# A change to a kernel

A Trainium2 kernel in raw Bass. Each change is traced through the code before it is run; then its result is given, and at the end why.

## The inputs

From the reference program:

~~~python
D_MODEL = 1024
BATCH = 1
SEQ = 256
DEPTH = 2
N_A_LAYERS = DEPTH // 2
N_B_LAYERS = DEPTH - N_A_LAYERS
A_HEADS = 4
A_QK_DIM = D_MODEL // 2 // A_HEADS
A_V_DIM = D_MODEL // A_HEADS
A_CHUNK = 64
GATE_SOFTCAP = 15.0
A_IN_DIM = 2 * A_HEADS * A_QK_DIM + 2 * A_HEADS * A_V_DIM + 2 * A_HEADS
B_GROUPS = ((128, 1), (512, 4), (2048, 16))
N_GROUPS = len(B_GROUPS)
B_HEAD_DIM = 64
B_HEADS = D_MODEL // B_HEAD_DIM
B_BLOCK = 128
REL_BUCKETS = 32
REL_MAX_DIST = 2048
D_FF = 2816
CONV_WIDTH = 3
EPS = 1e-6
kernel_name = "yoco_mlstm_dilated_attn_convffn"
_drawn_inputs = setup_inputs
def setup_inputs(seed: int = 0) -> dict:
    key = jax.random.key(seed)
    ks = jax.random.split(key, 20)
    f32 = jnp.float32
    nrm = lambda k, s, sc: jax.random.normal(k, s, f32) * sc
    att_w = N_GROUPS * B_HEADS * B_HEAD_DIM
    return {
        "x": nrm(ks[0], (BATCH, SEQ, D_MODEL), 1.0),
        "a_norm_g": 1.0 + nrm(ks[1], (N_A_LAYERS, D_MODEL), 0.02),
        "a_w_in": nrm(ks[2], (N_A_LAYERS, D_MODEL, A_IN_DIM), D_MODEL ** -0.5),
        "a_b_if": jnp.concatenate([nrm(ks[3], (N_A_LAYERS, A_HEADS), 0.1),
                                   3.0 + 3.0 * jax.random.uniform(ks[4], (N_A_LAYERS, A_HEADS), f32)], axis=-1),
        "a_hnorm_g": 1.0 + nrm(ks[5], (N_A_LAYERS, A_HEADS, A_V_DIM), 0.02),
        "a_w_out": nrm(ks[6], (N_A_LAYERS, A_HEADS * A_V_DIM, D_MODEL), (A_HEADS * A_V_DIM) ** -0.5),
        "kv_norm_g": 1.0 + nrm(ks[7], (D_MODEL,), 0.02),
        "w_kv": nrm(ks[8], (D_MODEL, 2 * att_w), D_MODEL ** -0.5),
        "b_norm_g": 1.0 + nrm(ks[9], (N_B_LAYERS, D_MODEL), 0.02),
        "b_w_q": nrm(ks[10], (N_B_LAYERS, D_MODEL, att_w), D_MODEL ** -0.5),
        "b_w_out": nrm(ks[11], (N_B_LAYERS, B_HEADS * B_HEAD_DIM, D_MODEL), (B_HEADS * B_HEAD_DIM) ** -0.5),
        "rel_bias": nrm(ks[12], (REL_BUCKETS, N_GROUPS * B_HEADS), 0.5),
        "f_norm_g": 1.0 + nrm(ks[13], (DEPTH, D_MODEL), 0.02),
        "f_w_up": nrm(ks[14], (DEPTH, D_MODEL, 2 * D_FF), D_MODEL ** -0.5),
        "f_conv_w": nrm(ks[15], (DEPTH, CONV_WIDTH, 2 * D_FF), CONV_WIDTH ** -0.5),
        "f_conv_b": nrm(ks[16], (DEPTH, 2 * D_FF), 0.01),
        "f_w_down": nrm(ks[17], (DEPTH, D_FF, D_MODEL), D_FF ** -0.5),
        "final_norm_g": 1.0 + nrm(ks[18], (D_MODEL,), 0.02),
    }
def setup_inputs(seed=0):
    import zlib
    import numpy as np
    out = dict(_drawn_inputs(seed))
    spreads = {}
    factors = {'a_hnorm_g': 4.619,
     'kv_norm_g': 8.0,
     'b_norm_g': 8.0,
     'f_norm_g': 2.861,
     'f_conv_b': 5.929,
     'final_norm_g': 2.901}
    for name, (base, spread) in spreads.items():
        noise = np.random.default_rng([zlib.crc32(name.encode()), seed]).standard_normal(out[name].shape)
        drawn = base * np.exp(spread * noise) if base else spread * noise
        out[name] = __import__('jax').numpy.asarray(drawn.astype(out[name].dtype))
    for name, factor in factors.items():
        out[name] = (out[name] * factor).astype(out[name].dtype)
    return out
~~~

## The kernel

This version passes the check below. Parts that the changes do not touch are left out, as marked.

~~~python
from contextlib import ExitStack
import concourse.bass as bass
import numpy as np
from concourse import mybir
P = 128
D = 1024
S = 256
KD = D // P
NT = S // P
CW = 256
SLOT = KD * CW
RING = 3
AH, DK, DV = 4, 128, 256
FF = 2816
KF = FF // P
PAIRS = FF // CW
NG, BH, DH = 3, 16, 64
HB = CW // DH
NHB = BH // HB
EPS = 1e-6
CAP = 15.0
BUCKETS, MAXD = 32, 2048
GROUPS = ((128, 1), (512, 4), (2048, 16))
DIST = 384
MASKED = -1e30
DOWN_K = ((0, 8), (8, 16), (16, 22))
U_IN, U_AOUT = 0, 12
U_UP0, U_DOWN0 = 16, 38
U_QKV, U_BOUT = 50, 86
U_UP1, U_DOWN1 = 90, 112
U_END = 124
T_IN, T_AOUT = U_IN, U_AOUT
T_UP0, T_DOWN0 = 16, 38
T_QKV, T_BOUT = 42, 78
T_UP1, T_DOWN1 = 82, 104
E_UP0, E_QKV, E_UP1, E_END = 24, 68, 140, 184
WARM = 18
PIECE = 2
SHARE = 7
OB0, OB1 = ((4, 5), (0, 1), (2, 3), (4, 5)), ((0, 1), (2, 3), (4, 5), (0, 1))
HEAD_K = 6
Y_POOL = 5
FB = (2, 3, 0, 1)
V_A, V_KV, V_B, V_F0, V_F1, V_FIN, V_HN = range(0, 56, 8)
V_CONV = 56
V_END = V_CONV + 2 * 4 * 2 * KF
BODY = (("q", 1), ("k", 1), ("q", 2), ("k", 2), ("v", 0), ("v", 1), ("v", 2), ("q", 0), ("k", 0))
U_BODY = 52
F32 = mybir.dt.float32
F32R = mybir.dt.float32r
ALU = mybir.AluOpType
ACT = mybir.ActivationFunctionType
def distance_tables():
    dist = 255 - np.arange(DIST)
    exact = BUCKETS // 2
    d = np.maximum(dist, 0)
    ratio = np.log(np.maximum(d, 1) / exact) / np.log(MAXD / exact)
    large = np.minimum(exact + (ratio * (BUCKETS - exact)).astype(np.int64), BUCKETS - 1)
    bucket = np.where(d < exact, d, large)
    onehot = (bucket[None, :] == np.arange(BUCKETS)[:, None]).astype(np.float32)
    mask = np.stack([np.where((dist >= 0) & (dist % dil == 0) & (dist <= win), 0.0, MASKED)
                     for win, dil in GROUPS]).astype(np.float32)
    group = np.repeat(np.eye(NG, dtype=np.float32), BH, axis=1)
    return onehot, mask, group
def build(nc, xT, vectors, b_if, a_w_in, a_w_out, w_kv, b_w_q, b_w_out, rel_bias, f_w_up,
          f_w_down, onehot, mask, group, out):
    ctx = ExitStack()
    with ctx:
        sems = {}
        def sem(name):
            sems[name] = ctx.enter_context(nc.semaphore(name))
            return sems[name]
        at = [(int(nc.sbuf_base) + 63) // 64 * 64]
        def place(name, shape, dt=F32, arena=None):
            cur = at if arena is None else arena
            n = 4
            for s in shape[1:]:
                n *= s
            t = nc.alloc_sbuf_tensor_at(name, shape, dt, offset=cur[0])
            cur[0] += (n + 63) // 64 * 64
            return t
# ... lines 82 to 84 left out
        X = place("X", [P, KD, S])
# ... lines 86 to 128 left out
        EE = place("EE", [P, AH, 384], F32, ar)
        SD = place("SD", [P, AH, 384], F32, ar)
        EB = place("EB", [P, AH, S], F32, ar)
# ... lines 132 to 139 left out
        QT = place("QT", [P, NG, 2, S], F32, ar)
        KT = place("KT", [P, NG, 2, S], F32, ar)
# ... lines 142 to 146 left out
        SB = place("SB", [P, 2, NG * S], F32, ar)
# ... lines 148 to 152 left out
        carry = place("carry", [P, 2], F32, ar)
        assert ar[0] <= nc.sbuf_usable_end, ar[0]
        ar = [base]
        Y = place("Y", [P, KD, S], F32, ar)
        assert at[0] <= nc.sbuf_usable_end
        bank = [ctx.enter_context(nc.psum_tensor(f"bank{b}", [P, 512], F32)) for b in range(3)]
        two = [ctx.enter_context(nc.psum_tensor(f"banks{b}", [P, 1024], F32)) for b in (34, 56)]
        bank += [two[0][:, 0:512], two[0][:, 512:1024], two[1][:, 0:512], two[1][:, 512:1024]]
        bank.append(ctx.enter_context(nc.psum_tensor("bank7", [P, 512], F32)))
        gb = bank[7][:, :].rearrange("p (c t) -> p c t", c=2)
        hb_ = bank[6][:, :].rearrange("p (c t) -> p c t", c=2)
        def sq(q):
            return sqf[:, :] if q == 8 * 5 - 1 else bank[6 + q % 2][:, 0:S]
        bvd = nc.dram_tensor("bias_by_distance", (NG * BH, DIST), F32, kind="Internal")
        raw_in = [sem(f"raw_in{s}") for s in range(RING)]
# ... lines 168 to 199 left out
        hss_done, hroot_done, hrs_done = sem("hss_done"), sem("hroot_done"), sem("hrs_done")
        sig_done, hn_done, hg_done = sem("sig_done"), sem("hn_done"), sem("hg_done")
        mhi_done, mlo_done = sem("mhi_done"), sem("mlo_done")
        t1_done, cA_done, cB_done = sem("t1_done"), sem("cA_done"), sem("cB_done")
        silu_done, mul_done = sem("silu_done"), sem("mul_done")
        hhi_done, hlo_done = sem("hhi_done"), sem("hlo_done")
        sc_done, smax_done, nmx_done = sem("sc_done"), sem("smax_done"), sem("nmx_done")
        exp_done, linv_done, p_done = sem("exp_done"), sem("linv_done"), sem("p_done")
        tr_done, pthi_done, ptlo_done = sem("tr_done"), sem("pthi_done"), sem("ptlo_done")
        vhi_done, pv_done = sem("vhi_done"), sem("pv_done")
        ahi_done, alo_done = sem("ahi_done"), sem("alo_done")
        yg_done = sem("yg_done")
        yn_done, yp_done = sem("yn_done"), sem("yp_done")
        block = ctx.enter_context(nc.Block())
        def rnd(n, i=0, step=0):
            return n // RING + i * (step // RING) if step else n // RING
        def ge(eng, s, v):
            if not (isinstance(v, int) and v <= 0):
                eng.wait_ge(s, v)
        def col(c):
            return vcols[:, c:c + 1]
        def head_out(hb, h, part):
            rows = slice((h % 2) * DH, (h % 2 + 1) * DH)
            dst = aTs[rows, bass.ds(hb * 2 + h // 2, 1), part, :]\
                .rearrange("p a (b t) -> p (a b) t", b=NT)
            src = bank[(7, 4)[h // 2]][rows, (h % 2) * S:(h % 2 + 1) * S]\
                .rearrange("p (b t) -> p b t", b=NT)[:, :, ::-1]
            return dst, src
        def n_v(n):
            last, j = divmod(n - U_BODY, 27)
            return last * 18 + 2 * (j - 4)
        def in_bank(t):
            return 5 if t == 3 else t % 3
        def qkv_bank(u, c, prologue):
            return 5 if prologue and 2 * u + c == 3 else (2 * u + c) % 3
        def conv_col(layer, tap, ch):
            return vcols[:, bass.ds(ch + (V_CONV + (4 * layer + tap) * 2 * KF), 1)]
        @block.sync
        def _(sp):
            def load(n, i, step, src, nk):
                s = n % RING
                if n >= RING:
                    sp.wait_ge(lo_done[s], rnd(n, i, step))
                sp.dma_start(raw[s][:, 0:nk * CW].rearrange("p (k c) -> p k c", c=CW),
                             src).then_inc(raw_in[s], 16)
            def cols(w, c):
                return w.rearrange("(k p) n -> p k n", p=P)[:, :, bass.ds(c, CW)]
            w_in = a_w_in[0]
            for half in range(2):
                ks = slice(4 * half, 4 * half + 4)
                sp.dma_start(X[:, ks, :], xT[:, ks, :]).then_inc(x_in[half], 16)
                sp.dma_start(raw[0][:, half * SLOT // 2:(half + 1) * SLOT // 2]
                             .rearrange("p (k c) -> p k c", c=CW), cols(w_in, 0)[:, ks, :])\
                    .then_inc(raw_in[0] if half else first_in[0], 16)
            for half in range(2):
                ks = slice(4 * half, 4 * half + 4)
                sp.dma_start(raw[1][:, half * SLOT // 2:(half + 1) * SLOT // 2]
                             .rearrange("p (k c) -> p k c", c=CW), cols(w_in, CW)[:, ks, :])\
# ... lines 258 to 266 left out
                def pair(n, i, step, p):
                    load(n, i, step, cols(w, p * CW), KD)
                    load(n + 1, i, step, cols(w, p * CW + FF), KD)
# ... lines 270 to 279 left out
            def block_unit(n, i, step, hb, kind, g):
                w = b_w_q[0] if kind == "q" else w_kv
                load(n, i, step, cols(w, hb * CW + (g + NG * (kind == "v")) * D), KD)
# ... lines 283 to 319 left out
            def lo(n, i=0, step=0, k0=0):
                s = n % RING
                pool.wait_ge(hi_done[s], rnd(n, i, step) + 1)
                for ka in range(k0 - k0 % PIECE, KD, PIECE):
                    kb, ka = ka + PIECE, max(ka, k0)
                    o = g.tensor_tensor(wlo[s][:, ka:kb, :], raw[s][:, ka * CW:kb * CW]
                                        .rearrange("p (k c) -> p k c", c=CW),
                                        whi[s][:, ka:kb, :].bitcast(F32), ALU.subtract)
                o.then_inc(lo_done[s], 1)
# ... lines 329 to 347 left out
        def _(act):
            a = nc.scalar
            def hi(n, i=0, step=0, k0=0, k1=KD):
                s = n % RING
                act.wait_ge(raw_in[s], (rnd(n, i, step) + 1) * 16)
                if n >= RING:
                    act.wait_ge(w_used[s], rnd(n, i, step))
                o = a.activation(whi[s][:, k0:k1, :], raw[s][:, k0 * CW:k1 * CW]
                                 .rearrange("p (k c) -> p k c", c=CW), ACT.Copy)
                if k1 == KD:
                    o.then_inc(hi_done[s], 1)
            def gained(k, sets):
                for dst, gain in sets:
                    a.activation(dst[:, bass.ds(k, 1), 0, :], X[:, bass.ds(k, 1), :], ACT.Copy,
                                 scale=vcols[:, bass.ds(k + gain, 1)]).then_inc(xhi_done, 1)
            def squared(k, q):
                a.activation(sq(q), X[:, bass.ds(k, 1), :].rearrange("p a t -> p (a t)"),
                             ACT.Square).then_inc(sq_done, 1)
            def post(k, q, sets, i=0, dq=0):
                act.wait_ge(x_new, q + i * dq + (1 - KD))
                act.wait_ge(acc_done, q + i * dq - 1)
                gained(k, sets)
                squared(k, q)
            def warm_root():
                a.activation(wroot[:, :], epsc[:, :], ACT.Sqrt).then_inc(warm, 1)
            def root_of(s, width, b):
                act.wait_ge(ss_done, s + 1)
                if s:
                    act.wait_ge(rstd_done, s)
                a.activation(rstd[:, 0:width], bank[b][:, 0:width], ACT.Sqrt, bias=epsc[:, 0:1],
                             scale=1.0 / D).then_inc(root_done, 1)
            def gate(k):
                act.wait_ge(ev_done, 16 + k + 1)
                a.activation(sig[:, k, :], sig[:, k, :], ACT.Sigmoid).then_inc(sig_done, 1)
            def m_hi(k):
                act.wait_ge(hg_done, k + 1)
                a.activation(xsB[:, k, 0, :], hm[:, k // 2, k % 2, :], ACT.Copy)\
                    .then_inc(mhi_done, 1)
# ... lines 386 to 478 left out
            def projected(u0, q0, sets):
                hi(u0 + 3)
                for u in range(4):
                    if u == 3:
                        for c in range(2):
                            act.wait_ge(x_new, q0 + 6 + c + (1 - KD))
                            gained(6 + c, sets)
                        for c in range(2):
                            act.wait_ge(acc_done, q0 + 6 + c - 1)
                            squared(6 + c, q0 + 6 + c)
                        warm_root()
                    else:
                        for c in range(2):
                            post(2 * u + c, q0 + 2 * u + c, sets)
                    for n in ((4,), (5,), (), (6,))[u]:
                        hi(u0 + n)
            projected(U_AOUT, 8, ((xsA, V_F0),))
            def ffn(layer, u_up, e_up, u_down, q0, sets, s):
                f0, p0 = 4 * PAIRS * layer, PAIRS * layer
                def first_tap(p, j):
                    g, c = divmod(j, 2)
                    act.wait_ge(ev_done, 4 * p + (e_up + j + 1))
                    ge(act, mul_done if g else silu_done, p + p0)
                    ch = p * 2 + (KF * g + c)
                    a.activation(cb[:, j, :], bank[FB[j]][:, 0:S], ACT.Identity,
                                 scale=conv_col(layer, 2, ch), bias=conv_col(layer, 3, ch))\
                        .then_inc(t1_done, 1)
                def h_hi(p):
                    act.wait_ge(mul_done, p + (p0 + 1))
                    a.activation(hs[:, bass.ds(p * 2, 2), 0, :], hb_, ACT.Copy)\
                        .then_inc(hhi_done, 1)
                def pair(n, p, i, step, first):
# ... lines 511 to 522 left out
                    first_tap(p, 3)
                pair(u_up, 0, 0, 0, True)
                with act.Fori(0, 3) as i:
                    for j in range(3):
# ... lines 527 to 544 left out
            def block(i, step, last):
                n0 = U_BODY + (27 if last else 0)
                hb = NHB - 1 if last else i
                def load_bias(h):
                    src = bass.AP(bvd, (hb * HB + h) * DIST, [[1, P], [BH * DIST, NG], [1, S]])
                    act.dma_start(Bi[:, h % 2, :, :], src).then_inc(bi_in[h], 16)
                def soft(s):
                    h, tt = divmod(s, 2)
                    w = NG * P * (1 + tt)
                    act.wait_ge(nmx_done, hb * 8 + (s + 1))
                    a.activation(SB[:, s % 2, 0:w], SB[:, s % 2, 0:w], ACT.Exp,
                                 bias=nmx[:, s:s + 1], accum_out=lsum[:, s:s + 1])\
                        .then_inc(exp_done, 1)
                def v_hi(j, c):
                    if c:
                        act.wait_ge(w_used[(n0 + j) % RING], rnd(n0 + j, i, step) + 1)
                    else:
                        act.wait_ge(tile_done, hb * 9 + (T_QKV + 2 + j + 1))
                    a.activation(Vh[:, c, BODY[j][1], :], bank[(2 * (2 + j) + c) % 3][:, 0:S],
                                 ACT.Copy, scale=rstd[:, S + c:S + c + 1]).then_inc(vhi_done, 1)
                def p_hi(s):
                    h, tt = divmod(s, 2)
                    act.wait_ge(tr_done, hb * 8 + (s + 1))
                    a.activation(PTh[:, h, :, tt:2 * tt + 1, :],
                                 two[1][:, 0:NG * (1 + tt) * P]
                                 .rearrange("p (g b q) -> p g b q", g=NG, b=1 + tt), ACT.Copy)\
                        .then_inc(pthi_done, 1)
                def a_hi(h):
                    act.wait_ge(pv_done, hb * 2 + (h // 2 + 1))
                    a.activation(*head_out(hb, h, 0), ACT.Copy).then_inc(ahi_done, 1)
                act.wait_ge(bv_out, 16)
                load_bias(0)
                load_bias(1)
                for j in range(4):
                    hi(n0 + j + 3, i, step)
                soft(0)
                for m in range(7):
                    if m < 6:
                        v_hi(4 + m // 2, m % 2)
                    soft(m + 1)
                    if m in (0, 2):
                        load_bias(m // 2 + 2)
                    p_hi(m)
                    if m:
                        h0 = (m + 1) % 2 * (KD // 2)
                        hi(n0 + 4 + (m - 1) // 2 + 3, i, step, h0, h0 + KD // 2)
                if not last:
                    hi(n0 + 7 + 3, i, step)
# ... lines 593 to 603 left out
            with act.Fori(0, NHB - 1) as i:
                block(i, 9, False)
            block(0, 0, True)
            projected(U_BOUT, 24, ((xsB, V_F1),))
            ffn(1, U_UP1, E_UP1, U_DOWN1, 32, (), 3)
# ... lines 609 to 613 left out
        def _(dve):
            v = nc.vector
            def lo(n, i=0, step=0, k0=0, k1=KD):
                if n % RING or n >= U_END:
                    return
                dve.wait_ge(hi_done[0], rnd(n, i, step) + 1)
                o = v.tensor_tensor(wlo[0][:, k0:k1, :],
                                    raw[0][:, k0 * CW:k1 * CW].rearrange("p (k c) -> p k c", c=CW),
                                    whi[0][:, k0:k1, :].bitcast(F32), ALU.subtract)
                if k1 == KD:
                    o.then_inc(lo_done[0], 1)
            def acc_clear(q):
                if q:
                    dve.wait_ge(ss_done, q // 8)
                v.memset(acc[:, :], 0.0).then_inc(acc_zero, 1)
                dve.wait_ge(acc_zero, q // 8 + 1)
            def gained(k, x0, sets, i=0, dq=0):
                for m, (dst, gain) in enumerate(sets):
                    dve.wait_ge(xhi_done, x0 + m + 1 + i * (dq * len(sets)))
                    v.scalar_tensor_tensor(dst[:, bass.ds(k, 1), 1, :], X[:, bass.ds(k, 1), :],
                                           vcols[:, bass.ds(k + gain, 1)],
                                           dst[:, bass.ds(k, 1), 0, :].bitcast(F32),
                                           ALU.mult, ALU.subtract).then_inc(xlo_done, 1)
            def added(q, i=0, dq=0):
                dve.wait_ge(sq_done, q + i * dq + 1)
                ge(dve, acc_done, q + i * dq)
                v.tensor_tensor(acc[:, :], acc[:, :], sq(q), ALU.add)\
                    .then_inc(acc_done, 1)
            def post(k, q, x0, sets, i=0, dq=0):
                gained(k, x0, sets, i, dq)
                if q < 8 * 5 - 1:
                    added(q, i, dq)
            def gated(k):
                dve.wait_ge(sig_done, k + 1)
                dve.wait_ge(hn_done, k // 2 + 1)
                hk = hm[:, k // 2, k % 2, :]
                v.scalar_tensor_tensor(hk, hk, col(V_HN + k), sig[:, k, :], ALU.mult, ALU.mult)\
                    .then_inc(hg_done, 1)
            def m_lo(k):
                dve.wait_ge(mhi_done, k + 1)
                v.tensor_tensor(xsB[:, k, 1, :], hm[:, k // 2, k % 2, :],
                                xsB[:, k, 0, :].bitcast(F32), ALU.subtract).then_inc(mlo_done, 1)
            def rstd_of(s, width):
                dve.wait_ge(root_done, s + 1)
                v.reciprocal(rstd[:, 0:width], rstd[:, 0:width]).then_inc(rstd_done, 1)
                dve.wait_ge(rstd_done, s + 1)
            def complete(c, m, n, i=0, step=0):
                if c:
                    dve.wait_ge(w_used[n % RING], rnd(n, i, step) + 1)
                else:
                    dve.wait_ge(tile_done, m + 1)
            def residual(k, c, m, n, b, i=0, step=0):
                complete(c, m, n, i, step)
                xk = X[:, bass.ds(k, 1), :].rearrange("p a t -> p (a t)")
                v.tensor_tensor(xk, xk, bank[b][:, 0:S], ALU.add).then_inc(x_new, 1)
# ... lines 669 to 695 left out
            def head_done(h):
                dve.wait_ge(den_abs, h + 1)
                v.tensor_tensor(den[:, h, :], den[:, h, :], EB[:, h, :], ALU.max)\
                    .then_inc(dmax_done, 1)
                dve.wait_ge(dmax_done, h + 1)
                v.reciprocal(den[:, h, :], den[:, h, :]).then_inc(dinv_done, 1)
                dve.wait_ge(dinv_done, h + 1)
                dve.wait_ge(num_done, h + 1)
                v.tensor_tensor(hm[:, h, :, :],
                                bank[3 + h][:, :].rearrange("p (c t) -> p c t", c=2),
                                den[:, h:h + 1, :].to_broadcast([P, 2, S]), ALU.mult)\
                    .then_inc(hm_done, 1)
            def head_normed(h):
                dve.wait_ge(hroot_done, h // 2 + 1)
                v.reciprocal(hrs[:, h, :], hroot[:, h, :]).then_inc(hrs_done, 1)
                dve.wait_ge(hrs_done, h + 1)
                v.tensor_tensor(hm[:, h, :, :], hm[:, h, :, :],
                                hrs[:, h:h + 1, :].to_broadcast([P, 2, S]), ALU.mult)\
                    .then_inc(hn_done, 1)
# ... lines 715 to 797 left out
            for k in (4, 6):
# ... lines 799 to 801 left out
                m_lo(k + 1)
            def outproj(u0, t0, q0, x0, sets, banks):
                acc_clear(q0)
                for u in range(4):
                    for c in range(2):
                        residual(2 * u + c, c, t0 + u, u0 + u, banks[u][c])
                    if u == 1:
                        lo(u0 + 3)
                        lo(u0 + 4)
                    for c in range(2):
                        dve.wait_ge(x_new, q0 + 2 * u + c + 1 - KD)
                        post(2 * u + c, q0 + 2 * u + c, x0 + 2 * u + c, sets)
            outproj(U_AOUT, T_AOUT, 8, 8, ((xsA, V_F0),), OB0)
            def ffn(layer, u_up, t_up, u_down, t_down, q0, x0, sets, s):
                f0, p0 = 4 * PAIRS * layer, PAIRS * layer
                def scaled(p, j, n, i, step):
                    g, c = divmod(j, 2)
                    complete(c, p * 2 + (t_up + g), n + g, i, step)
                    u = bank[FB[j]][:, 0:S]
                    v.tensor_tensor(u, u, rstd[:, 0:S], ALU.mult).then_inc(ev_done, 1)
                def taps(p, j):
                    g, c = divmod(j, 2)
                    dve.wait_ge(t1_done, 4 * p + (f0 + j + 1))
                    v.scalar_tensor_tensor(cb[:, j, 1:S], bank[FB[j]][:, 0:S - 1],
                                           conv_col(layer, 1, p * 2 + (KF * g + c)),
                                           cb[:, j, 1:S], ALU.mult, ALU.add).then_inc(cA_done, 1)
                    dve.wait_ge(cA_done, 4 * p + (f0 + j + 1))
                    v.scalar_tensor_tensor(cb[:, j, 2:S], bank[FB[j]][:, 0:S - 2],
                                           conv_col(layer, 0, p * 2 + (KF * g + c)),
                                           cb[:, j, 2:S], ALU.mult, ALU.add).then_inc(cB_done, 1)
                def product(p):
                    dve.wait_ge(silu_done, p + (p0 + 1))
                    dve.wait_ge(cB_done, 4 * p + (f0 + 4))
                    v.tensor_tensor(hb_, gb, cb[:, 2:4, :], ALU.mult).then_inc(mul_done, 1)
                def h_lo(p):
                    dve.wait_ge(hhi_done, p + (p0 + 1))
                    v.tensor_tensor(hs[:, bass.ds(2 * p, 2), 1, :], hb_,
                                    hs[:, bass.ds(2 * p, 2), 0, :].bitcast(F32), ALU.subtract)\
                        .then_inc(hlo_done, 1)
                def pair(n, p, i, step, first):
# ... lines 842 to 856 left out
                    taps(p, 2)
                pair(u_up, 0, 0, 0, True)
                with dve.Fori(0, 3) as i:
                    for j in range(3):
# ... lines 861 to 880 left out
                with dve.Fori(0, 3) as i:
                    column(i, u_down, i, 3, False)
                column(3, u_down + 9, 0, 0, True)
            dve.wait_ge(bv_out, 16)
            ffn(0, U_UP0, T_UP0, U_DOWN0, T_DOWN0, 16, 16, ((xsA, V_KV), (xsB, V_B)), 1)
            def block(i, step, last):
                n0 = U_BODY + (27 if last else 0)
                hb = NHB - 1 if last else i
                def evac(j, c):
                    if j < 7 or not last:
                        read_qkv(n0 + j, i, step, hb * 9 + (2 + j), 2 + j, c, *BODY[j])
                def biased(s):
                    h, tt = divmod(s, 2)
                    w = P * (1 + tt)
                    dve.wait_ge(sc_done, hb * 8 + (s + 1))
                    if tt == 0:
                        dve.wait_ge(bi_in[h], hb * 16 + 16)
                    if s >= 2:
                        dve.wait_ge(tr_done, hb * 8 + (s - 1))
                    v.memset(carry[:, s % 2:s % 2 + 1], 0.0)
                    bb = Bi[:, h % 2, :, :] if tt else Bi[:, h % 2, :, P:S]
                    v.tensor_tensor_reduce(
                        out=SB[:, s % 2, 0:NG * w].rearrange("p (g f) -> p g f", g=NG),
                        in0=two[0][:, 0:NG * w].rearrange("p (g f) -> p g f", g=NG), in1=bb,
                        scale=1.0, scalar=-3e38, op0=ALU.add, op1=ALU.max,
                        accum_out=mxx[:, s:s + 1]).then_inc(smax_done, 1)
                    dve.wait_ge(smax_done, hb * 8 + (s + 1))
                    v.tensor_scalar(nmx[:, s:s + 1], mxx[:, s:s + 1], -1.0, None, ALU.mult)\
                        .then_inc(nmx_done, 1)
                def normed(s):
                    w = NG * P * (1 + s % 2)
                    dve.wait_ge(exp_done, hb * 8 + (s + 1))
                    v.reciprocal(linv[:, s:s + 1], lsum[:, s:s + 1]).then_inc(linv_done, 1)
                    dve.wait_ge(linv_done, hb * 8 + (s + 1))
                    v.tensor_scalar(SB[:, s % 2, 0:w], SB[:, s % 2, 0:w], linv[:, s:s + 1], None,
                                    ALU.mult).then_inc(p_done, 1)
                def p_lo(s):
                    h, tt = divmod(s, 2)
                    dve.wait_ge(pthi_done, hb * 8 + (s + 1))
                    v.tensor_tensor(PTl[:, h, :, tt:2 * tt + 1, :],
                                    two[1][:, 0:NG * (1 + tt) * P]
                                    .rearrange("p (g b q) -> p g b q", g=NG, b=1 + tt),
                                    PTh[:, h, :, tt:2 * tt + 1, :].bitcast(F32), ALU.subtract)\
                        .then_inc(ptlo_done, 1)
                def a_lo(h):
                    dve.wait_ge(ahi_done, hb * HB + (h + 1))
                    dst, src = head_out(hb, h, 1)
                    v.tensor_tensor(dst, src, head_out(hb, h, 0)[0].bitcast(F32), ALU.subtract)\
                        .then_inc(alo_done, 1)
                for j in range(4):
# ... lines 931 to 951 left out
            def read_qkv(n, i, step, m, u, c, kind, g):
                complete(c, m + T_QKV, n, i, step)
                ps = bank[qkv_bank(u, c, n < U_BODY)][:, 0:S]
                if kind == "q":
                    o = v.scalar_tensor_tensor(
                        QT[:, g, c, :].rearrange("p (a t) -> p a t", a=NT)[:, :, ::-1],
                        ps.rearrange("p (a t) -> p a t", a=NT), DH ** -0.5,
                        rstd[:, 0:S].rearrange("p (a t) -> p a t", a=NT), ALU.mult, ALU.mult)
                elif kind == "k":
                    o = v.tensor_tensor(KT[:, g, c, :], ps, rstd[:, 0:S], ALU.mult)
                else:
                    dve.wait_ge(vhi_done, (n_v(n) + c + 1) + (i * 6 if step else 0))
                    o = v.scalar_tensor_tensor(Vl[:, c, g, :], ps, rstd[:, S + c:S + c + 1],
                                               Vh[:, c, g, :].bitcast(F32), ALU.mult, ALU.subtract)
                o.then_inc(ev_done, 1)
# ... lines 967 to 983 left out
        def _(pe):
            t_ = nc.tensor
            def three(ps, hi_w, lo_w, hi_x, lo_x, first, last):
                t_.matmul(ps, hi_w, hi_x, start=first, stop=False)
                t_.matmul(ps, hi_w, lo_x, start=False, stop=False)
                return t_.matmul(ps, lo_w, hi_x, start=False, stop=last)
            def unit(n, xs, banks, i=0, step=0, ks=(0, KD), ktot=KD, wait_bank=(), k_wait=None,
                     part=None, token_major=False):
                s = n % RING
# ... lines 993 to 999 left out
                for k, c in order:
# ... lines 1001 to 1016 left out
                    if (k, c) == order[-1] and k == k1 - 1:
                        mm.then_inc(w_used[s], 1)
                    elif last:
                        mm.then_inc(tile_done, 1)
            def sums(s, b, tokens):
                pe.wait_ge(acc_done, 8 * (s + 1))
                mm = t_.matmul(bank[b][:, 0:S], ones[:], acc[:, :], start=True, stop=True)
                if tokens:
                    for tt in range(NT):
                        mm = t_.matmul(bank[b][:, S + tt:S + tt + 1], acc[:, tt * P:(tt + 1) * P],
                                       ones[:, 0:1], start=True, stop=True)
                mm.then_inc(ss_done, 1)
            def first_wait(k):
                pe.wait_ge(xlo_done, k + 1)
                if k == 0:
                    pe.wait_ge(first_lo, 1)
                elif k == 4:
                    pe.wait_ge(lo_done[0], 1)
# ... lines 1035 to 1037 left out
            for u in range(12):
# ... lines 1039 to 1050 left out
                if u == 1:
                    pe.wait_ge(wgl_done, 1)
                    for k in range(KD):
                        for part in range(2):
                            mm = t_.matmul(bank[3][:, 0:S],
                                           wg4[:, k, :, :].rearrange("p j c -> p (j c)"),
                                           xsA[:, k, part, :], start=k == part == 0,
                                           stop=k == KD - 1 and part == 1)
                    mm.then_inc(gates_ps, 1)
                if u == 2:
                    pe.wait_ge(c_in, 64)
                    t_.matmul(bank[6][0:NG * BH, 0:DIST], rb[:, :], oh[:, :], start=True,
                              stop=False)
                    t_.matmul(bank[6][0:NG * BH, 0:DIST], gs[:, :], mk[:, :], start=False,
                              stop=True).then_inc(bt_done, 1)
                if u == 4:
                    pe.wait_ge(gmx_lo, 2)
                    for st in range(NT):
                        mm = t_.transpose(bank[4][:, st * AH:(st + 1) * AH],
                                          gc[:, st * P:(st + 1) * P], ident[0:AH, 0:AH])
                    mm.then_inc(ct_done, 1)
                    for h in range(AH):
                        t_.matmul(bank[5 + h // 2][:, (h % 2) * S:(h % 2 + 1) * S], selr[:, h, :],
                                  gmx[:, 0, :], start=True, stop=True).then_inc(mb_done, 1)
                    for h in range(AH):
                        mm = t_.matmul(bank[(3, 7)[h // 2]][:, (h % 2) * S:(h % 2 + 1) * S],
                                       selr[:, h, :], gmx[:, 1, :], start=True, stop=True)
                        if h % 2:
                            mm.then_inc(eb_done, 1)
                if u == 5:
                    pe.wait_ge(ev_done, 8)
# ... lines 1082 to 1097 left out
                for h in heads:
                    b = bank[3 + h]
                    pe.wait_ge(ev_done, 2 * (4 + h) + 2)
                    for c in range(2):
# ... lines 1102 to 1104 left out
                        mm = t_.matmul(b[:, c * S + P:(c + 1) * S], Vm[:, 1, cs],
                                       SD[:, h, S:384], start=False, stop=True)
                    mm.then_inc(num_done, 1)
                if u in (7, 9):
                    for h in (0, 1) if u == 7 else (2, 3):
# ... lines 1110 to 1113 left out
                        if h % 2:
                            mm.then_inc(hss_done, 1)
            def outproj(u0, e0, xs, k_wait, q0, banks, begun):
                if not begun:
                    unit(u0, xs, banks[0], k_wait=k_wait, part=(0, HEAD_K))
                pe.wait_ge(ev_done, e0)
                unit(u0 + 1, xs, banks[1], part=(0, HEAD_K))
                unit(u0, xs, banks[0], k_wait=k_wait, part=(HEAD_K, KD))
                unit(u0 + 1, xs, banks[1], part=(HEAD_K, KD))
                unit(u0 + 2, xs, banks[2])
                unit(u0 + 3, xs, banks[3], wait_bank=[(x_new, q0 - KD + c + 1) for c in range(2)])
            def ffn(u_up, f0, u_down, p0, xs, x0, q0, s):
                def pair(n, p, i, step, first):
                    for g in range(2):
                        if first:
                            waits = [(x_new, q0 - KD - 3 + 2 * g + c) for c in range(2)]
                        else:
                            waits = [(cB_done, 4 * p + (f0 - 4 + 2 * g + c + 1)) for c in range(2)]
                        unit(n + g, xs, FB[2 * g:2 * g + 2], i, step, wait_bank=waits,
                             k_wait=(lambda k: pe.wait_ge(xlo_done, x0 + k + 1))
                             if first and not g else None)
                        if first and not g:
                            sums(s, 6, False)
# ... lines 1137 to 1149 left out
            def tile_of(n, i, step, ev, u, c, kind, k_wait=None, midway=None):
# ... lines 1151 to 1155 left out
                ps = bank[qkv_bank(u, c, n < U_BODY)][:, 0:CW]
                cs = slice(c * P, (c + 1) * P)
                xs = xsB if kind == "q" else xsA
                for k in range(KD):
# ... lines 1160 to 1164 left out
                    if kind == "v":
                        t_.matmul(ps, xs[:, k, 0, cs], whi[s][:, k, :], start=first, stop=False)
                        t_.matmul(ps, xs[:, k, 0, cs], wlo[s][:, k, :], start=False, stop=False)
                        mm = t_.matmul(ps, xs[:, k, 1, cs], whi[s][:, k, :], start=False, stop=last)
                    else:
                        mm = three(ps, whi[s][:, k, cs], wlo[s][:, k, cs], xs[:, k, 0, :],
                                   xs[:, k, 1, :], first, last)
                mm.then_inc(w_used[s] if c else tile_done, 1)
            def block(i, step, last):
                n0 = U_BODY + (27 if last else 0)
                hb = NHB - 1 if last else i
                def tile(j, c, midway=None):
                    if j < 7 or not last:
                        tile_of(n0 + j, i, step, hb * 18 + (E_QKV + 2 * (2 + j)), 2 + j, c,
                                BODY[j][0], midway=midway)
                    elif midway:
                        midway()
                def scores(s):
                    h, tt = divmod(s, 2)
                    rows = slice((h % 2) * DH, (h % 2 + 1) * DH)
                    w = P * (1 + tt)
                    if s == 0:
                        pe.wait_ge(ev_done, hb * 18 + (E_QKV + 12))
                    else:
                        pe.wait_ge(smax_done, hb * 8 + s)
                    for g in range(NG):
                        mm = t_.matmul(two[0][:, g * w:(g + 1) * w],
                                       QT[rows, g, h // 2, tt * P:(tt + 1) * P],
                                       KT[rows, g, h // 2, 0:w], start=True, stop=True)
                    mm.then_inc(sc_done, 1)
                def turned(s):
                    tt = s % 2
                    pe.wait_ge(p_done, hb * 8 + (s + 1))
                    if s:
                        pe.wait_ge(ptlo_done, hb * 8 + s)
                    for b in range(NG * (1 + tt)):
                        mm = t_.transpose(two[1][:, b * P:(b + 1) * P],
                                          SB[:, s % 2, b * P:(b + 1) * P], ident[:])
                    mm.then_inc(tr_done, 1)
                def mixed(c, midway=None):
                    pe.wait_ge(ptlo_done, hb * 8 + (4 * c + 4))
                    if c == 0:
                        pe.wait_ge(ev_done, hb * 18 + (E_QKV + 18))
                    else:
                        pe.wait_ge(smax_done, hb * 8 + 8)
                    ps = bank[(7, 4)[c]][:, :].rearrange("p (h t) -> p h t", h=2)
                    cs = slice(c * P, (c + 1) * P)
                    for g in range(NG):
                        if midway and g == 1:
                            midway()
                        for kt in range(NT):
                            ph, pl = (x[:, 2 * c:2 * c + 2, g, 2 * kt:2 + kt, :]
                                      .rearrange("p h b q -> p h (b q)") for x in (PTh, PTl))
                            mm = three(ps[:, :, kt * P:S], Vh[:, kt, g, cs], Vl[:, kt, g, cs],
                                       ph, pl, g == kt == 0, g == NG - 1 and kt == 1)
                    mm.then_inc(pv_done, 1)
                def projected(k0, k1, midway=None):
                    s = U_BOUT % RING
                    pe.wait_ge(lo_done[s], rnd(U_BOUT) + 1)
                    pe.wait_ge(alo_done, HB * (NHB - 1))
                    pe.wait_ge(ev_done, E_UP1)
                    for k in range(k0, k1):
                        if midway and k == k0 + 2:
                            midway()
                        for c in range(2):
                            cs = slice(c * P, (c + 1) * P)
                            three(bank[c][:, 0:S], whi[s][:, k, cs], wlo[s][:, k, cs],
                                  aTs[:, k, 0, :], aTs[:, k, 1, :], k == 0, False)
                for j in range(4):
                    tile(j, 0)
                    tile(j, 1)
                for m in range(7):
                    tile(4 + m // 2, m % 2, lambda: turned(m - 1) if m else scores(0))
                    scores(m + 1)
                if last:
                    projected(0, 5, lambda: turned(6))
                else:
                    tile(7, 1, lambda: turned(6))
                mixed(0, lambda: turned(7))
                if last:
# ... lines 1245 to 1249 left out
            for u in range(2):
# ... lines 1251 to 1253 left out
                if u == 0:
                    sums(2, 7, True)
            with pe.Fori(0, NHB - 1) as i:
                block(i, 9, False)
            block(0, 0, True)
            outproj(U_BOUT, E_UP1, aTs, lambda k: pe.wait_ge(alo_done, 2 * k + 2), 24,
                    OB1, True)
            ffn(U_UP1, 4 * PAIRS, U_DOWN1, PAIRS, xsB, 32, 32, 3)
            pe.wait_ge(acc_done, 8 * 5 - 1)
            t_.matmul(bank[6][:, 0:S], ones[:], acc[:, :], start=True, stop=False)
            pe.wait_ge(sq_done, 8 * 5)
            t_.matmul(bank[6][:, 0:S], ones[:], sq(8 * 5 - 1), start=False, stop=True)\
                .then_inc(ss_done, 1)
def laid_out(inputs):
    def cols(a):
        return np.asarray(a).reshape(-1, P).T
    g = {n: np.asarray(a) for n, a in inputs.items()}
    vectors = [g["a_norm_g"], g["kv_norm_g"], g["b_norm_g"], g["f_norm_g"][0], g["f_norm_g"][1],
# ... lines 1272 to 1283 left out
def kernel(**inputs):
    import concourse.bacc as bacc
    from concourse.bass_utils import run_bass_kernel_spmd
    nc = bacc.Bacc("TRN2", target_bir_lowering=False, num_devices=1)
    arrays = laid_out(inputs)
    args = [nc.dram_tensor(f"in_{n}", a.shape, mybir.dt.from_np(a.dtype), kind="ExternalInput").ap()
            for n, a in arrays.items()]
    out = nc.dram_tensor("out", (P, KD, S), F32, kind="ExternalOutput").ap()
    build(nc, *args, out)
    r = run_bass_kernel_spmd(nc, [{f"in_{n}": a for n, a in arrays.items()}], core_ids=[0])
    return np.ascontiguousarray(r.results[0]["out"].transpose(2, 1, 0).reshape(1, S, D))
~~~

## The check

Each version is built for the chip and then run in the instruction-level simulator with its race detector on. The run must end, and the outputs must be finite and agree with the reference within bounds. A version can fail by a data race, a semaphore race, a deadlock, NaN or inf, wrong values, a read of memory that it has not written, or a refusal by the build. The simulator fills memory that was never written with NaN and refuses most reads of bytes that still belong to an earlier tile.

## Change 1, to the kernel above

~~~diff
--- before.py
+++ after.py
@@ -41,6 +41,7 @@
 HEAD_K = 6
 Y_POOL = 5
 FB = (2, 3, 0, 1)
+PV_BANK = (5, 4)
 V_A, V_KV, V_B, V_F0, V_F1, V_FIN, V_HN = range(0, 56, 8)
 V_CONV = 56
 V_END = V_CONV + 2 * 4 * 2 * KF
@@ -156,9 +157,10 @@
         Y = place("Y", [P, KD, S], F32, ar)
         assert at[0] <= nc.sbuf_usable_end
         bank = [ctx.enter_context(nc.psum_tensor(f"bank{b}", [P, 512], F32)) for b in range(3)]
-        two = [ctx.enter_context(nc.psum_tensor(f"banks{b}", [P, 1024], F32)) for b in (34, 56)]
-        bank += [two[0][:, 0:512], two[0][:, 512:1024], two[1][:, 0:512], two[1][:, 512:1024]]
-        bank.append(ctx.enter_context(nc.psum_tensor("bank7", [P, 512], F32)))
+        s_ps = ctx.enter_context(nc.psum_tensor("banks345", [P, 1536], F32))
+        t_ps = ctx.enter_context(nc.psum_tensor("banks67", [P, 1024], F32))
+        bank += [s_ps[:, b * 512:(b + 1) * 512] for b in range(3)]
+        bank += [t_ps[:, b * 512:(b + 1) * 512] for b in range(2)]
         gb = bank[7][:, :].rearrange("p (c t) -> p c t", c=2)
         hb_ = bank[6][:, :].rearrange("p (c t) -> p c t", c=2)
         def sq(q):
@@ -222,12 +224,18 @@
             rows = slice((h % 2) * DH, (h % 2 + 1) * DH)
             dst = aTs[rows, bass.ds(hb * 2 + h // 2, 1), part, :]\
                 .rearrange("p a (b t) -> p (a b) t", b=NT)
-            src = bank[(7, 4)[h // 2]][rows, (h % 2) * S:(h % 2 + 1) * S]\
+            src = bank[PV_BANK[h // 2]][rows, (h % 2) * S:(h % 2 + 1) * S]\
                 .rearrange("p (b t) -> p b t", b=NT)[:, :, ::-1]
             return dst, src
         def n_v(n):
             last, j = divmod(n - U_BODY, 27)
             return last * 18 + 2 * (j - 4)
+        def head_of(s):
+            return 2 * (s // 4) + s % 2, s // 2 % 2
+        def score_out(s):
+            w = NG * P * (1 + s // 2 % 2)
+            c = s % 2 * (768 if s // 2 % 2 else 512)
+            return s_ps[:, c:c + w]
         def in_bank(t):
             return 5 if t == 3 else t % 3
         def qkv_bank(u, c, prologue):
@@ -549,7 +557,7 @@
                     src = bass.AP(bvd, (hb * HB + h) * DIST, [[1, P], [BH * DIST, NG], [1, S]])
                     act.dma_start(Bi[:, h % 2, :, :], src).then_inc(bi_in[h], 16)
                 def soft(s):
-                    h, tt = divmod(s, 2)
+                    h, tt = head_of(s)
                     w = NG * P * (1 + tt)
                     act.wait_ge(nmx_done, hb * 8 + (s + 1))
                     a.activation(SB[:, s % 2, 0:w], SB[:, s % 2, 0:w], ACT.Exp,
@@ -563,10 +571,10 @@
                     a.activation(Vh[:, c, BODY[j][1], :], bank[(2 * (2 + j) + c) % 3][:, 0:S],
                                  ACT.Copy, scale=rstd[:, S + c:S + c + 1]).then_inc(vhi_done, 1)
                 def p_hi(s):
-                    h, tt = divmod(s, 2)
+                    h, tt = head_of(s)
                     act.wait_ge(tr_done, hb * 8 + (s + 1))
                     a.activation(PTh[:, h, :, tt:2 * tt + 1, :],
-                                 two[1][:, 0:NG * (1 + tt) * P]
+                                 t_ps[:, 0:NG * (1 + tt) * P]
                                  .rearrange("p (g b q) -> p g b q", g=NG, b=1 + tt), ACT.Copy)\
                         .then_inc(pthi_done, 1)
                 def a_hi(h):
@@ -582,8 +590,8 @@
                     if m < 6:
                         v_hi(4 + m // 2, m % 2)
                     soft(m + 1)
-                    if m in (0, 2):
-                        load_bias(m // 2 + 2)
+                    if m in (1, 2):
+                        load_bias(m + 1)
                     p_hi(m)
                     if m:
                         h0 = (m + 1) % 2 * (KD // 2)
@@ -890,7 +898,7 @@
                     if j < 7 or not last:
                         read_qkv(n0 + j, i, step, hb * 9 + (2 + j), 2 + j, c, *BODY[j])
                 def biased(s):
-                    h, tt = divmod(s, 2)
+                    h, tt = head_of(s)
                     w = P * (1 + tt)
                     dve.wait_ge(sc_done, hb * 8 + (s + 1))
                     if tt == 0:
@@ -901,24 +909,24 @@
                     bb = Bi[:, h % 2, :, :] if tt else Bi[:, h % 2, :, P:S]
                     v.tensor_tensor_reduce(
                         out=SB[:, s % 2, 0:NG * w].rearrange("p (g f) -> p g f", g=NG),
-                        in0=two[0][:, 0:NG * w].rearrange("p (g f) -> p g f", g=NG), in1=bb,
+                        in0=score_out(s).rearrange("p (g f) -> p g f", g=NG), in1=bb,
                         scale=1.0, scalar=-3e38, op0=ALU.add, op1=ALU.max,
                         accum_out=mxx[:, s:s + 1]).then_inc(smax_done, 1)
                     dve.wait_ge(smax_done, hb * 8 + (s + 1))
                     v.tensor_scalar(nmx[:, s:s + 1], mxx[:, s:s + 1], -1.0, None, ALU.mult)\
                         .then_inc(nmx_done, 1)
                 def normed(s):
-                    w = NG * P * (1 + s % 2)
+                    w = NG * P * (1 + head_of(s)[1])
                     dve.wait_ge(exp_done, hb * 8 + (s + 1))
                     v.reciprocal(linv[:, s:s + 1], lsum[:, s:s + 1]).then_inc(linv_done, 1)
                     dve.wait_ge(linv_done, hb * 8 + (s + 1))
                     v.tensor_scalar(SB[:, s % 2, 0:w], SB[:, s % 2, 0:w], linv[:, s:s + 1], None,
                                     ALU.mult).then_inc(p_done, 1)
                 def p_lo(s):
-                    h, tt = divmod(s, 2)
+                    h, tt = head_of(s)
                     dve.wait_ge(pthi_done, hb * 8 + (s + 1))
                     v.tensor_tensor(PTl[:, h, :, tt:2 * tt + 1, :],
-                                    two[1][:, 0:NG * (1 + tt) * P]
+                                    t_ps[:, 0:NG * (1 + tt) * P]
                                     .rearrange("p (g b q) -> p g b q", g=NG, b=1 + tt),
                                     PTh[:, h, :, tt:2 * tt + 1, :].bitcast(F32), ALU.subtract)\
                         .then_inc(ptlo_done, 1)
@@ -1179,35 +1187,36 @@
                                 BODY[j][0], midway=midway)
                     elif midway:
                         midway()
-                def scores(s):
-                    h, tt = divmod(s, 2)
-                    rows = slice((h % 2) * DH, (h % 2 + 1) * DH)
+                def scores(t):
+                    hp, tt = divmod(t, 2)
                     w = P * (1 + tt)
-                    if s == 0:
+                    if t == 0:
                         pe.wait_ge(ev_done, hb * 18 + (E_QKV + 12))
                     else:
-                        pe.wait_ge(smax_done, hb * 8 + s)
+                        pe.wait_ge(smax_done, hb * 8 + 2 * t)
                     for g in range(NG):
-                        mm = t_.matmul(two[0][:, g * w:(g + 1) * w],
-                                       QT[rows, g, h // 2, tt * P:(tt + 1) * P],
-                                       KT[rows, g, h // 2, 0:w], start=True, stop=True)
-                    mm.then_inc(sc_done, 1)
+                        for j in range(2):
+                            rows = slice(j * DH, (j + 1) * DH)
+                            mm = t_.matmul(score_out(2 * t + j)[:, g * w:(g + 1) * w],
+                                           QT[rows, g, hp, tt * P:(tt + 1) * P],
+                                           KT[rows, g, hp, 0:w], start=True, stop=True)
+                            if g == NG - 1:
+                                mm.then_inc(sc_done, 1)
                 def turned(s):
-                    tt = s % 2
+                    tt = head_of(s)[1]
                     pe.wait_ge(p_done, hb * 8 + (s + 1))
                     if s:
                         pe.wait_ge(ptlo_done, hb * 8 + s)
                     for b in range(NG * (1 + tt)):
-                        mm = t_.transpose(two[1][:, b * P:(b + 1) * P],
+                        mm = t_.transpose(t_ps[:, b * P:(b + 1) * P],
                                           SB[:, s % 2, b * P:(b + 1) * P], ident[:])
                     mm.then_inc(tr_done, 1)
                 def mixed(c, midway=None):
                     pe.wait_ge(ptlo_done, hb * 8 + (4 * c + 4))
                     if c == 0:
                         pe.wait_ge(ev_done, hb * 18 + (E_QKV + 18))
-                    else:
                         pe.wait_ge(smax_done, hb * 8 + 8)
-                    ps = bank[(7, 4)[c]][:, :].rearrange("p (h t) -> p h t", h=2)
+                    ps = bank[PV_BANK[c]][:, :].rearrange("p (h t) -> p h t", h=2)
                     cs = slice(c * P, (c + 1) * P)
                     for g in range(NG):
                         if midway and g == 1:
@@ -1235,7 +1244,8 @@
                     tile(j, 1)
                 for m in range(7):
                     tile(4 + m // 2, m % 2, lambda: turned(m - 1) if m else scores(0))
-                    scores(m + 1)
+                    if m % 2:
+                        scores(m // 2 + 1)
                 if last:
                     projected(0, 5, lambda: turned(6))
                 else:
~~~

### Trace

1. The diff, hunk by hunk.
- `PV_BANK = (5, 4)`: the P·V outputs move from banks 7, 4 to banks 5, 4.
- PSUM: `two` (banks 3-4, 5-6) and bank 7 become `s_ps` (banks 3-5) and `t_ps` (banks 6-7). The list `bank[0..7]` keeps its numbering.
- `head_out` reads `PV_BANK`. New `head_of(s)` and `score_out(s)`.
- ACT: `soft` and `p_hi` use `head_of`; `p_hi` reads `t_ps`; `load_bias(2)` and `(3)` move from m=0, 2 to m=1, 2.
- DVE: `biased`, `normed` and `p_lo` use the new order and banks.
- - PE: `scores(t)` does two heads at once, waiting on `smax_done` after t=0; `turned` writes `t_ps`; `mixed` moves its `smax_done` wait to c=0; the loop calls `scores` only for m=0 and odd m.

2. PSUM space and names. Banks 0-2, then 1536 fp32 (6 KiB, three banks), then 1024 (two banks) make 8 banks. `bank[3..5]` are the three slices of `s_ps`, and `bank[6..7]` those of `t_ps`. Every printed user of `two` is rewritten. `gb`, `hb_` and `sq` still name banks 7 and 6.

3. Order of heads. `scores(t)` has hp, tt = divmod(t, 2) and s = 2t+j, so s = 4hp+2tt+j. `head_of(s)` gives h = 2(s//4)+s%2 = 2hp+j and tt = s//2%2. Trips: s=0 (0,0), 1 (1,0), 2 (0,1), 3 (1,1), 4 (2,0), 7 (3,1). The operands use `QT[rows, g, hp, ...]` with rows j*64, which is the old `h // 2`, `h % 2`. PE, DVE and ACT agree.

4. Score columns. tt=0: w = 384 at column 0 (bank 3) or 512 (bank 4). tt=1: 768 columns at 0 (bank 3 and the first half of 4) or 768 (the second half of 4 and bank 5). Matmul pieces with tt=1 start at 0, 256, 512 and 768, 1024, 1280, each 256 wide, so none crosses a bank. The last ends at 1536, exactly the tensor.

5. Can `biased(s)` read a bank that PE is still writing for the partner head? `sc_done` rises for j=0 at g=2, before j=1's g=2 matmul. With tt=1 the order is (0,j0) bank 3, (0,j1) bank 4, (1,j0) 3, (1,j1) 5, (2,j0) 4, (2,j1) 5. When s=2 is announced only the bank 5 write is outstanding, while `biased(2)` reads banks 3 and 4. The Trainium skill's TensorE page states that matmuls start and complete in program order, so the j1 write to bank 4 is finished. With tt=0 the outstanding write is in bank 4 and the read is in bank 3. The collision that the PSUM page warns of does not occur here.

6. The same page warns of writes from different row tiles into one bank at the same time. Rows 0-63 and 64-127 alternate, and only bank 4 is shared, by (0,j1) and (2,j0). Between them on PE stand (1,j0) and (1,j1), and (2,j0) uses the row group that (1,j0) must first stream through. Neighbouring matmuls always name different banks. All have `start=True, stop=True`, so a cleared written-bit costs no partial sum.

7. Reuse of the score banks inside a block. `pe.wait_ge(smax_done, hb * 8 + 2 * t)`: t=1 waits for 2, t=2 for 4, t=3 for 6. Every earlier `biased` has then read its scores.

8. Bank 4 is now written by `scores(0)` (s=1), where formerly bank 4 was first touched by s=1 behind `smax_done`. Does the previous block's `a_lo(2)` or `a_lo(3)` still read bank 4? `scores(0)` waits for `ev_done` at hb*18+E_QKV+12. The prologue accounts for 4 past E_QKV and j=0..3 give 8, so this is the last of those evacuations in the current block. `a_lo` uses its own `hb`, so its calls belong to the preceding body on the strict-FIFO DVE queue. It waits for `ahi_done`, so ACT's reads are before it. That `ev_done` value follows both. Bank 5, written at `scores(1)`, is later still. The calls themselves are in the partly left out `block`.

9. Bank 5 before the first block: `qkv_bank` gives 5 to prologue tile 3; its evacuation precedes E_QKV+12. Bank 7 before `turned`: `sums(2, 7, True)` writes it and ACT's root reads it into `rstd`; the evacuations need `rstd`, and `p_done` comes after them on DVE.

10. Does `t_ps` get rewritten early? `turned(s)` waits `ptlo_done` hb*8+s for s>0; for s=0 it waits `p_done`, raised on DVE after the preceding body's `p_lo(7)`. Then `p_hi` and `p_lo` read 384 or 768 columns, as written.

11. `mixed`. c=0 waits `ptlo_done` 4, which covers s=0..3: heads 0 and 1 in both halves, exactly `PTh[:, 0:2]`. c=1 waits 8. `smax_done` 8 at c=0 frees banks 3-5 and precedes c=1 on the same queue. The `turned(7)` midway writes banks 6 and 7 while the open group sits in bank 5, so no accumulation bits are lost.

12. Does the earlier `smax_done` 8 make a cycle? `biased(7)` needs `tr_done` 6, from `turned(5)` in trip m=6, and `sc_done` 8, from `scores(3)` in trip m=5. Both are ahead of `mixed(0)`. `turned(7)` inside `mixed(0)` waits `p_done` 8 anyway, which needs `biased(7)`.

13. PE trips: m=0 `scores(0)`; m=1 `turned(0)`, `scores(1)`; m=3 `turned(2)`, `scores(2)`; m=5 `turned(4)`, `scores(3)`. The old `scores(2)` was issued at m=1 waiting for `smax_done` 2: same place, same value. Odd s come earlier than before. `biased(2)` needs `tr_done` 1, which `turned(0)` gives before `scores(1)`. So the left-out DVE loop gets no later score than it had.

14. Bias slots. `Bi[:, 0]` is used by s=0, 2, and `Bi[:, 1]` by s=1, 3. At m=1 `soft(2)` waits `nmx_done` 3, so `biased(2)` has read slot 0 before `load_bias(2)`. At m=2 `soft(3)` waits 4 before `load_bias(3)`. `biased(4)` and `(5)` have tt=0 and wait `bi_in[2]`, `bi_in[3]`. With the old place m=0 slot 0 would have been overwritten; the move matches the new order. The next block's loads follow `soft(7)`.

15. `SB[:, s % 2]`: `biased(s)` waits `tr_done` s-1, i.e. `turned(s-2)`. The widths in `soft`, `normed` and `turned` all use `head_of`.

16. After the last block, `OB1` writes banks 2, 3, then 4, 5. Bank 3 was freed by `smax_done` 8. Before `unit(u0 + 2)`, the part with k=7 waits `alo_done` 16, all `a_lo` reads of banks 4 and 5. ACT's `squared` into banks 6 and 7 waits `x_new`, which DVE raises after `p_lo(7)`.

17. Weighing. No deciding fault appears. The riskiest new access is s=1's early write to bank 4 in `scores(0)` of the next block, closed by `pe.wait_ge(ev_done, hb * 18 + (E_QKV + 12))` behind `a_lo` on DVE; next is the shared bank 4 in `scores(1)`, closed by the placement of `if g == NG - 1`. The left-out parts of `block` hold the only residual doubt. The forecast is a pass.

Verdict before the run: it passes the check (chance of passing: 87 in 100).

### Result

The version failed with a data race.

~~~text
PsumBankConflict: PSUM bank conflict (core 0): PE WRITE(banks345) and the earlier PE WRITE(banks345) both use PSUM bank 4, partitions 0-31, and nothing orders them: the earlier instruction is PE instruction #2792 and engine PE is only synchronized with PE instructions through #2751. PSUM collision: two Tensor Engine matmuls from different row tiles (stationary operands at SBUF partitions 64 and 0, tiling mode 64x128) write the same PSUM bank quadrant (partitions 0-127 and 0-127) without ordering. The PE array runs different row tiles of one tiling mode concurrently; on trn2 this is NRT error 1004 (PSUM_COLLISION) at 4 or more fp32 columns per matmul and silently wrong sums at 1-2 columns.
Prior Instruction I-5948 :  PE Matmult out=[dt.float32@banks345_set+768:[[1536, 128], [1, 256]]] in=[dt.float32@KT_108_set+98304:[[1536, 64], [1, 256]], dt.float32@QT_107_set+98432:[[1536, 64], [1, 128]]] start_tensor_calc=True stop_tensor_calc=True tile_size=(64, 128) tile_position=(64, 0) 
Current Instruction I-5951 :  PE Matmult out=[dt.float32@banks345_set+512:[[1536, 128], [1, 256]]] in=[dt.float32@KT_108_set+1024:[[1536, 64], [1, 256]], dt.float32@QT_107_set+1152:[[1536, 64], [1, 128]]] start_tensor_calc=True stop_tensor_calc=True tile_size=(64, 128) tile_position=(0, 0)  update:S[sc_done]++1
~~~

## Trying a fix

The message pairs two matmuls of `scores(t)` with tt=1. The earlier write, at column 768 with row tile 64, is g=0, j=1. The current one, at 512 with row tile 0 and the `sc_done` update, is g=2, j=0. `score_out` gives each head 768 columns, so both pieces fall in bank 4, columns 512-1023. Step 6 saw the sharing but took issue order and the matmuls between as separation; row tiles run concurrently, and no wait stands between the writes. The new interleaved `for j in range(2):` over this layout set it off. Two heads fill three banks exactly, so one bank must be shared. A repair can wait for the first write's completion before the second. Waiting there also finishes j=1's bank 4 write before s=2t is announced to DVE. With tt=0 the banks differ.

~~~diff
--- before.py
+++ after.py
@@ -213,4 +213,5 @@
         yg_done = sem("yg_done")
         yn_done, yp_done = sem("yn_done"), sem("yp_done")
+        mid_done = sem("mid_done")
         block = ctx.enter_context(nc.Block())
         def rnd(n, i=0, step=0):
@@ -1198,7 +1199,11 @@
                         for j in range(2):
                             rows = slice(j * DH, (j + 1) * DH)
+                            if tt and g == NG - 1 and j == 0:
+                                pe.wait_ge(mid_done, hb * 2 + (hp + 1))
                             mm = t_.matmul(score_out(2 * t + j)[:, g * w:(g + 1) * w],
                                            QT[rows, g, hp, tt * P:(tt + 1) * P],
                                            KT[rows, g, hp, 0:w], start=True, stop=True)
+                            if tt and g == 0 and j == 1:
+                                mm.then_inc(mid_done, 1)
                             if g == NG - 1:
                                 mm.then_inc(sc_done, 1)
~~~

`mid_done` rises on the column-768 write itself, and PE waits for it before the column-512 write, so bank 4 changes row tile only after completion. Each block raises it twice, at hp=0 and hp=1, matching `hb * 2 + (hp + 1)`; the next increment is issued after the wait, and the awaited matmul precedes it, so no deadlock arises. One more semaphore is needed. A hidden fault in the left-out DVE order remains possible, but the printed waits favour a pass. Chance of passing: 86 in 100.

The patched version passed the check.

The run confirms that the wait on `mid_done` closes the conflict in bank 4 and that no other fault shows in the simulator; the patched version was not run on a chip. The patch cures the fault. In each tt=1 call the wait orders the g=0, j=1 write before the g=2, j=0 matmul, and the two heads stay interleaved in the loop. No other printed line needs the same mending.

## Why change 1 failed

The deciding rule is on the Trainium skill's PSUM page: different row tiles may not write the same bank at the same time, and software has to synchronise them. Before the change each `scores(s)` call held one head, hence one row tile, and `pe.wait_ge(smax_done, hb * 8 + s)` stood between the heads of a block. The page measured error 1004 at four or more columns; here there are 256, which is in that range. Whether this pair, with two matmuls between them, would meet in time on a chip is not shown, as this kernel was not run there.

The trace in hindsight. Step 6 went wrong. It found the exact pair, "only bank 4 is shared, by (0,j1) and (2,j0)", and then closed it because "(2,j0) uses the row group that (1,j0) must first stream through". That orders (2,j0) behind (1,j0), the same row tile; it was assumed, with no rule behind it, that this also puts it behind the write of (0,j1) in the other row tile. "Neighbouring matmuls always name different banks" tests adjacency, which is not the rule.

Step 5 leaned on matmuls starting and completing in program order. That sentence of the TensorE page does not lift the PSUM page's row-tile rule, a tension that should have been named. Step 17 then cited "the placement of `if g == NG - 1`", which orders DVE after PE and says nothing about two PE writes. In the patched version the wait on `mid_done` supplies that order.

To carry over. When matmuls from different row tiles (here stationary operands at partitions 0 and 64) are interleaved, list the banks and quadrants each row tile writes. Where a bank and quadrant is on both lists and the two matmuls are of one tiling mode, the later write needs an explicit drain of PE, or a wait that follows the earlier matmul's completion, directly or through another engine, even with other matmuls in between.
